# A change to a kernel

A Trainium2 kernel in Tile for eight cores. Each change is traced through the code before it is run; then its result is given, and at the end why.

## The inputs

From the reference program:

~~~python
D_MODEL = 1024
BATCH = 1
SEQ = 512
DEPTH = 1
GRID_W = 64
CTX_LEN = 256
MLA_HEADS = 8
QK_NOPE = 64
QK_ROPE = 32
QK_HEAD = QK_NOPE + QK_ROPE
V_HEAD = 64
Q_LORA = 256
KV_LORA = 128
AXIS_DIM = QK_ROPE // 2
ROPE_BASE = 10000.0
Q_BLOCK = 128
MLA_WIDTH = MLA_HEADS * V_HEAD
GMLP_GROUPS = 8
GMLP_GROUP_DIM = 64
GMLP_WIDTH = GMLP_GROUPS * GMLP_GROUP_DIM
CHUNK = 128
D_MIX = MLA_WIDTH + GMLP_WIDTH
KV_COLS = KV_LORA + QK_ROPE
Q_START = KV_COLS
U_START = KV_COLS + Q_LORA
V_START = U_START + GMLP_WIDTH
IN_COLS = V_START + GMLP_WIDTH
D_FF = 2816
N_MOD = 9
EPS = 1e-6
kernel_name = "hymba_mla_gmlp_macaron_dit_layer"
_drawn_inputs = setup_float32
def setup_float32(seed: int = 0) -> dict:
    key = jax.random.key(0)
    ks = jax.random.split(key, 26)
    f32 = jnp.float32
    def dense(k, shape, fan_in, gain=1.0):
        return jax.random.normal(k, shape, f32) * (gain * fan_in ** -0.5)
    def gain_vec(k, shape):
        return 1.0 + 0.02 * jax.random.normal(k, shape, f32)
    L = DEPTH
    return {
        "x": jax.random.normal(ks[0], (BATCH, SEQ, D_MODEL), f32),
        "c": jax.random.normal(ks[1], (BATCH, D_MODEL), f32),
        "ctx": jax.random.normal(ks[2], (BATCH, CTX_LEN, D_MODEL), f32),
        "c_ctx": jax.random.normal(ks[3], (D_MODEL,), f32),
        "w_ada": dense(ks[4], (L, D_MODEL, N_MOD * D_MODEL), D_MODEL, 0.5),
        "b_ada": 0.02 * jax.random.normal(ks[5], (L, N_MOD * D_MODEL), f32),
        "norm1_w": gain_vec(ks[6], (L, D_MODEL)),
        "ffn1_w1": dense(ks[7], (L, D_MODEL, D_FF), D_MODEL),
        "ffn1_w3": dense(ks[8], (L, D_MODEL, D_FF), D_MODEL),
        "ffn1_w2": dense(ks[9], (L, D_FF, D_MODEL), D_FF),
        "norm2_w": gain_vec(ks[10], (L, D_MODEL)),
        "w_in": dense(ks[11], (L, D_MODEL, IN_COLS), D_MODEL),
        "q_a_norm_w": gain_vec(ks[12], (L, Q_LORA)),
        "w_uq": dense(ks[13], (L, Q_LORA, MLA_HEADS * QK_HEAD), Q_LORA),
        "kv_a_norm_w": gain_vec(ks[14], (L, KV_LORA)),
        "w_ukv": dense(ks[15], (L, KV_LORA, MLA_HEADS * (QK_NOPE + V_HEAD)), KV_LORA),
        "q_norm_w": gain_vec(ks[16], (L, QK_HEAD)),
        "k_norm_w": gain_vec(ks[17], (L, QK_HEAD)),
        "v_norm_w": gain_vec(ks[18], (L, GMLP_GROUPS, GMLP_GROUP_DIM)),
        "w_s": dense(ks[19], (L, GMLP_GROUPS, CHUNK, CHUNK), CHUNK),
        "b_s": gain_vec(ks[20], (L, GMLP_GROUPS, CHUNK)),
        "w_out": dense(ks[21], (L, D_MIX, D_MODEL), D_MIX),
        "norm3_w": gain_vec(ks[22], (L, D_MODEL)),
        "ffn2_w1": dense(ks[23], (L, D_MODEL, D_FF), D_MODEL),
        "ffn2_w3": dense(ks[24], (L, D_MODEL, D_FF), D_MODEL),
        "ffn2_w2": dense(ks[25], (L, D_FF, D_MODEL), D_FF),
    }
def setup_float32(seed=0):
    import zlib
    import numpy as np
    out = dict(_drawn_inputs(seed))
    spreads = {}
    factors = {'ctx': 8.0,
     'c_ctx': 2.791,
     'b_ada': 2.837,
     'norm1_w': 8.0,
     'norm2_w': 8.0,
     'q_a_norm_w': 30.691,
     'w_uq': 2.962,
     'kv_a_norm_w': 35.809,
     'q_norm_w': 26.722,
     'k_norm_w': 30.375,
     'v_norm_w': 34.678,
     'b_s': 34.398,
     'norm3_w': 37.916}
    for name, (base, spread) in spreads.items():
        noise = np.random.default_rng([zlib.crc32(name.encode()), seed]).standard_normal(out[name].shape)
        drawn = base * np.exp(spread * noise) if base else spread * noise
        out[name] = __import__('jax').numpy.asarray(drawn.astype(out[name].dtype))
    for name, factor in factors.items():
        out[name] = (out[name] * factor).astype(out[name].dtype)
    return out
def setup_inputs():
    return {k: jnp.asarray(v).astype(jnp.bfloat16) for k, v in setup_float32(0).items()}
~~~

## The kernel

This version passes the check below.

~~~python
import numpy as np
import concourse.bass as bass
from concourse import mybir
BF = mybir.dt.bfloat16
F32 = mybir.dt.float32
FH = mybir.dt.float16
I32 = mybir.dt.int32
ALU = mybir.AluOpType
ACT = mybir.ActivationFunctionType
X = mybir.AxisListType.X
RG = [list(range(8))]
EPS = 1e-6
GSC = 1.0 / 64
RSS = 10.20185195878799
RSR, RSB, RSC = 2.5264356169986852, -1.675414360244762, 2.767891360046134
CORES = ("core_a", "core_b", "hbm")
def input_shard_spec():
    return {
        "ffn1_w1": (None, None, CORES),
        "ffn1_w3": (None, None, CORES),
        "ffn1_w2": (None, CORES, None),
        "ffn2_w1": (None, None, CORES),
        "ffn2_w3": (None, None, CORES),
        "ffn2_w2": (None, CORES, None),
        "w_uq": (None, None, CORES),
        "w_ukv": (None, None, CORES),
        "w_s": (None, CORES, None, None),
        "b_s": (None, CORES, None),
        "v_norm_w": (None, CORES, None),
    }
def rope_tables():
    rows = np.repeat(np.arange(8, dtype=np.float32), 64)
    cols = np.tile(np.arange(64, dtype=np.float32), 8)
    inv = (10000.0 ** (-np.arange(0, 16, 2, dtype=np.float32) / 16)).astype(np.float32)
    ar, ac = rows[:, None] * inv, cols[:, None] * inv
    ang = np.concatenate([ar, ar, ac, ac], axis=-1)
    sign = np.array(([-1.0] * 8 + [1.0] * 8) * 2, dtype=np.float32)
    cs = np.concatenate([np.cos(ang), np.sin(ang) * sign], axis=-1).astype(np.float32)
    return np.ascontiguousarray(cs.reshape(4, 128, 64).transpose(1, 0, 2))
PERM = [8 + i for i in range(8)] + list(range(8)) + [24 + i for i in range(8)] + [16 + i for i in range(8)]
SWAP = ((0, 8), (8, 0), (16, 24), (24, 16))
MT = [(0, 128), (128, 128), (256, 96)]
F = "fine"
def step(g):
    for v in g:
        if v is not F:
            return
def weave(main, *sides):
    for i, _ in enumerate(main):
        for start, g in sides:
            if i >= start:
                step(g)
def drain(*gens):
    live = list(gens)
    while live:
        live = [g for g in live if next(g, "end") != "end"]
def seq(*gens):
    for g in gens:
        yield from g
def pause(n):
    for _ in range(n):
        yield
def kernel(tc, ins, outs):
    nc = tc.nc
    with tc.manual_schedule(), \
            tc.sbuf_pool(name="sb", bufs=1) as sb, \
            tc.tile_pool(name="wk", bufs=2) as wk, \
            tc.tile_pool(name="dr", bufs=1, space=bass.MemoryType.DRAM) as dr, \
            tc.tile_pool(name="ps", bufs=2, space=bass.MemoryType.PSUM) as ps:
        body(tc, nc, ins, outs[0], sb, wk, dr, ps)
def body(tc, nc, ins, out, sb, wk, dr, ps):
    V, S, T, P, Q = nc.vector, nc.scalar, nc.tensor, nc.gpsimd, nc.sync
    def mk(name, shape, dt=BF):
        return sb.tile(shape, dt, name=name)
    def up_ps():
        return ps.tile([128, 2, 256], F32, tag="up", bufs=3, name="up")
    def dn_ps():
        return ps.tile([128, 512], F32, tag="dn", bufs=2, name="dn")
    def ms_ps(shape, dt=F32):
        return ps.tile(shape, dt, tag="ms", bufs=3, name="ms")
    mall1 = mk("mall1", [128, 8, 2, 2], F32)
    mall2 = mk("mall2", [128, 8, 7, 2], F32)
    rc1 = [[mk(f"rc1_{c}{t}", [128, 8, 128], FH) for t in range(2)] for c in range(3)]
    rc2 = [[mk(f"rc2_{c}{t}", [128, 8, 128]) for t in range(2)] for c in range(2)]
    rc3 = [mk(f"rc3_{c}", [128, 8, 128]) for c in range(4)]
    rc3 = [[t[:]] for t in rc3[:3]] + [[rc3[3][0:64], rc3[3][64:128]]]
    latA = [mk(f"latA{c}", [128, 2 if c == 0 else 4, 8, 32], FH) for c in range(3)]
    h2A = [mk(f"h2A{c}", [128, 8, 8, 32], FH) for c in range(2)]
    h3A = [[mk(f"h3A{c}{h}", [128, 8, 4, 32]) for h in range(2)] for c in range(2)]
    outS = [[mk(f"outS{c}{h}", [128, 512 if c == 3 else 1024]) for h in range(2 if c == 3 else 1)] for c in range(4)]
    rc3s = sum(rc3, [])
    shared = [mall1, mall2, *sum(rc1 + rc2 + h3A + outS, []), *latA, *h2A]
    ccm = tc.collective(replica_groups=RG, shared_outs=[t[:] for t in shared] + rc3s, sems=len(shared) + len(rc3s))
    cc = ccm.__enter__()
    slot = {id(t): s for t, s in zip(shared + rc3s, cc.sems)}
    def send(t, d, s, **kw):
        return cc.remote_dma_broadcast_einops(d, s, remote_sem=slot[id(t)], **kw)
    def arrive(t, n):
        cc.wait_inc(slot[id(t)], n, acquire=[t if any(t is a for a in rc3s) else t[:]])
    A2A = dict(rearrange="R (S p) (c e) -> S (c p) R e", sizes=dict(p=16, e=128))
    cvec = mk("cvec", [16, 128])
    nvec = mk("nvec", [24, 128])
    def ldvec(dst, i, n, q=Q):
        a = ins[n]
        a = a.rearrange("(o d) -> o d", o=1) if len(a.shape) == 1 else a
        q.dma_start(out=dst[i * 8:(i + 1) * 8, :], in_=a[0].rearrange("(t p) -> t p", p=128))
    xt = [mk(f"xt{c}", [128, 2, 1024]) for c in range(3)]
    xsrc = [ins["ctx"][0], ins["x"][0][0:256], ins["x"][0][256:512]]
    def ldx(c, ts=(0, 1)):
        for t in ts:
            Q.dma_start(out=xt[c][:, t, :], in_=xsrc[c].rearrange("(r t p) d -> t r p d", r=8, t=2)[t])
    ldx(0)
    ldvec(cvec, 0, "c", S)
    ldvec(cvec, 1, "c_ctx", S)
    tiny = mk("tiny", [1, 2], F32)
    V.memset(tiny[:], 0.0)
    def preload(func):
        S.activation(tiny[:, 1:2], tiny[:, 0:1], func)
    preload(ACT.Silu)
    spq = Q.partition_id()
    wada = ins["w_ada"][0].rearrange("(k p) f -> p k f", p=128)
    wa1 = mk("wa1", [128, 8, 256])
    wa2 = wk.tile([128, 8, 896], BF, tag="big", bufs=1, name="wa2")
    Q.dma_start(out=wa1[:], in_=wada[:, :, 0:2048].rearrange("p k (r f) -> r p k f", r=8)[bass.ds(spq, 1)].rearrange("r p k f -> (r p) k f"))
    bada1 = mk("bada1", [1, 256])
    bada2 = mk("bada2", [1, 896])
    Q.dma_start(out=bada1[:], in_=ins["b_ada"][:, 0:2048].rearrange("o (r f) -> r o f", r=8)[bass.ds(spq, 1)].rearrange("r o f -> (r o) f"))
    identf = mk("identf", [128, 128], F32)
    V.memset(identf[:], 1.0)
    P.affine_select(out=identf[:], in_=identf[:], compare_op=ALU.is_equal, fill=0.0, base=0, pattern=[[-1, 128]], channel_multiplier=1)
    for i, n in enumerate(["norm1_w", "norm2_w", "norm3_w"]):
        ldvec(nvec, i, n)
    w13 = [(mk("w1_1", [128, 8, 352])[:], mk("w3_1", [128, 8, 352])[:], mk("w2_1", [128, 3, 1024])[:])]
    def ldw(q, f, n):
        w = w13[f - 1][n]
        if n < 2:
            src = ins[f"ffn{f}_w{(1, 3)[n]}"][0].rearrange("(k p) f -> p k f", p=128)
            for k in (0, 4) if f == 2 else ():
                q.dma_start(out=w[:, k:k + 4], in_=src[:, k:k + 4])
            if f == 1:
                q.dma_start(out=w, in_=src)
        else:
            w2d = ins[f"ffn{f}_w2"][0]
            q.dma_start(out=w[:, 0:2, :], in_=w2d[0:256].rearrange("(k p) d -> p k d", p=128))
            q.dma_start(out=w[0:96, 2, :], in_=w2d[256:352])
    ldw(Q, 1, 0)
    scr = dr.tile([16, 1], F32, name="scr")
    gates = [0]
    def hold(ap):
        i = gates[0]
        gates[0] += 1
        Q.dma_start(out=scr[i:i + 1, :], in_=ap)
    ident = mk("ident", [128, 128])
    V.tensor_copy(ident[:], identf[:])
    identh = mk("identh", [128, 128], FH)
    V.tensor_copy(identh[:], identf[:])
    ones = mk("ones", [128, 64], FH)
    V.memset(ones[:], 1.0)
    warm = mk("warm", [128, 256], FH)
    V.memset(warm[:], 0.0)
    hilo = mk("hilo", [1, 2, 2])
    V.memset(hilo[:, :, 0:1], 1.0)
    V.memset(hilo[:, :, 1:2], 0.0)
    scf = mk("scf", [128, 2, 8], F32)
    sc = mk("sc", [128, 8, 2, 2])
    def rsqrt(xs, shape, tag):
        y, z, u, w = (wk.tile(shape, F32, tag=tag + c, name=tag + c) for c in "yzuw")
        V.tensor_scalar(y[:].bitcast(I32), xs.bitcast(I32), -0.5, float(0x5F3759DF - 2**31), ALU.mult, ALU.add)
        yield F
        if len(shape) == 2:
            for i in range(shape[1]):
                V.scalar_tensor_tensor(z[:, i:i + 1], y[:, i:i + 1], y[:, i:i + 1], xs[:, i:i + 1], ALU.mult, ALU.mult)
        else:
            V.tensor_tensor(z[:], y[:], y[:], ALU.mult)
            yield F
            V.tensor_tensor(z[:], z[:], xs, ALU.mult)
        yield F
        V.scalar_tensor_tensor(u[:], z[:], RSB, z[:], ALU.add, ALU.mult)
        V.scalar_tensor_tensor(w[:], z[:], -RSR, y[:], ALU.add, ALU.mult)
        yield F
        V.scalar_tensor_tensor(y[:], u[:], RSC, w[:], ALU.add, ALU.mult)
        yield F
        return y
    def fill(n, own=False):
        w = dn_ps()[:, 0:256] if own else up_ps()[:, 0, :]
        for _ in range(n):
            T.matmul(w, identh[:], warm[:], start=True, stop=True)
    kT = mk("kT", [97, 768], FH)
    qT = mk("qT", [97, 512], FH)
    vaug = mk("vaug", [128, 6, 65])
    negm = mk("negm", [128, 4, 97])
    P.memset(kT[96:97, :], 1.0)
    P.memset(vaug[:], 1.0)
    P.memset(negm[:], 0.0)
    lats = [mk(f"lat{c}", [128, 2 if c == 0 else 4, 32], FH) for c in range(3)]
    for l in lats:
        P.memset(l[:], 0.0)
    pv = ms_ps([128, 40], BF)
    fill(2)
    T.transpose(pv[:, 0:16], cvec[:], ident[0:16, 0:16])
    S.activation(scf[:], pv[:, 0:16].rearrange("p (v t) -> p v t", v=2), ACT.Silu)
    scv = sc[:].rearrange("p t v h -> p v t h")
    V.tensor_copy(scv[:, :, :, 0], scf[:])
    V.tensor_tensor(scv[:, :, :, 1], scf[:], scv[:, :, :, 0], ALU.subtract)
    nw = mk("nw", [128, 3, 8], F32)
    mloc1 = mk("mloc1", [128, 2, 2], F32)
    mloc2 = mk("mloc2", [128, 7, 2], F32)
    def ada(n, w, b, dst, mall):
        pm = ms_ps([128, n, 2, 2])
        for i in range(n):
            for k in range(8):
                T.matmul(pm[:, i], w[:, k, i * 128:(i + 1) * 128], sc[:, k], start=(k == 0), stop=False)
            T.matmul(pm[:, i], b[:, i * 128:(i + 1) * 128], hilo[:], start=False, stop=True)
            if i % 2 == 1 and n > 2:
                yield
        V.tensor_reduce(dst[:], pm[:], X, ALU.add)
        arrive(mall, send(mall, mall[:].rearrange("p r m v -> p r (m v)"), dst[:].rearrange("p m v -> p (m v)"), repeat="R p f -> S p R f"))
        yield
    A1 = mk("A1", [128, 8, 2], F32)
    B1 = mk("B1", [128, 8, 2], F32)
    def mod(mall, i):
        return mall[:].rearrange("p r m v -> p (r m) v")[:, i * 8:(i + 1) * 8, :]
    held = []
    hT = [mk(f"hT{c}", [128, 8, 256], FH) for c in range(3)]
    xns = {}
    def pre_sq(ch):
        ss = wk.tile([128, 2], F32, tag="pss", name="pss")
        junk2 = wk.tile([128, 1024], BF, tag="part", bufs=4, name="junk2")
        d = 1 if ch == 0 else 0
        V.scalar_tensor_tensor(junk2[:], xt[ch][:, d, :], 1.0, xt[ch][:, d, :], ALU.mult, ALU.mult, accum_out=ss[:, d:d + 1])
        junk = wk.tile([128, 1024], BF, tag="pjunk", bufs=1, name="pjunk")
        S.activation(junk[:], xt[ch][:, 1 - d, :], ACT.Square, accum_out=ss[:, 1 - d:2 - d])
        return ss
    def pre_xn(ch, ss):
        m = wk.tile([128, 2], F32, tag="pm", name="pm")
        V.tensor_scalar(m[:], ss[:], RSS / 1024, RSS * EPS, ALU.mult, ALU.add)
        r = yield from rsqrt(m[:], [128, 2], "pn")
        yield
        xn = xt[ch][:].bitcast(FH)
        for t in range(2):
            V.tensor_scalar(xn[:, t, :], xt[ch][:, t, :], r[:, t:t + 1], None, ALU.mult)
        return xn
    def pre_tr(xn, q):
        pt = ms_ps([128, 4, 256], FH)
        for c in range(4):
            for t in range(2):
                T.transpose(pt[:, c, t * 128:(t + 1) * 128], xn[:, t, (q * 4 + c) * 128:(q * 4 + c + 1) * 128], identh[:])
        return pt
    def pre_mod(ch, pt, q, c):
        v, e = 1 if ch == 0 else 0, q * 4 + c
        if q:
            V.tensor_scalar(hT[ch][:, e, :], pt[:, c, :], A1[:, e, v:v + 1], B1[:, e, v:v + 1], ALU.mult, ALU.add)
        else:
            S.activation(hT[ch][:, e, :], pt[:, c, :], ACT.Identity, bias=B1[:, e, v:v + 1], scale=A1[:, e, v:v + 1])
    def pre(ch):
        ss = pre_sq(ch)
        if ch:
            yield from pause(2)
        xn = yield from pre_xn(ch, ss)
        if ch:
            yield from pause(2)
            for q in range(2):
                pt = pre_tr(xn, q)
                for c in range(4):
                    pre_mod(ch, pt, q, c)
                yield
        else:
            yield
            pts = [pre_tr(xn, q) for q in range(2)]
            yield
            for c in range(4):
                for q in range(2):
                    pre_mod(ch, pts[q], q, c)
    def part_mm(pd, lhs_list, w_list, n, js):
        last = len(lhs_list) - 1
        for j in js:
            T.matmul(pd, lhs_list[j], w_list[j][:, n * 512:(n + 1) * 512], start=(j == 0), stop=(j == last))
    def part_out(lhs_list, w_list, pt, n, act=True, up=False):
        pd = up_ps()[:].rearrange("p a b -> p (a b)") if up else dn_ps()[:]
        part_mm(pd, lhs_list, w_list, n, range(len(lhs_list)))
        if n == 0 or act:
            S.copy(pt[:, n * 512:(n + 1) * 512], pd)
        else:
            V.tensor_copy(pt[:, n * 512:(n + 1) * 512], pd)
    KORD = (0, 1, 4, 2, 5, 3, 6, 7)
    def ffn(f, rhs, dst, kouter=None):
        w1, w3, w2 = w13[f - 1]
        dt = FH if f == 1 else BF
        gs = []
        pus = [up_ps() for _ in MT] if kouter else []
        if kouter:
            for i, k in enumerate(kouter):
                for pu, (m0, m) in zip(pus, MT):
                    T.matmul(pu[0:m, 0, :], w1[:, k, m0:m0 + m], rhs(k), start=(i == 0), stop=(i == 7))
                if i in (2, 5, 7):
                    yield
        for j, (m0, m) in enumerate(MT):
            pu = pus[j] if kouter else up_ps()
            for a, w in ((0, w1), (1, w3))[1 if kouter else 0:]:
                for k in range(8):
                    T.matmul(pu[0:m, a, :], w[:, k, m0:m0 + m], rhs(k), start=(k == 0), stop=(k == 7))
                if a == 0:
                    yield
            s = wk.tile([128, 256], F32, tag="silu", bufs=2, name="silu")
            S.activation(s[0:m, :], pu[0:m, 0, :], ACT.Silu)
            g = wk.tile([128, 256], dt, tag=f"g{j}", bufs=2, name=f"g{j}")
            V.scalar_tensor_tensor(g[0:m, :], pu[0:m, 1, :], GSC if f == 1 else 1.0, s[0:m, :], ALU.mult, ALU.mult)
            gs.append(g)
            held.append(s)
            yield
        for t in range(2):
            pt = wk.tile([128, 1024], dt, tag="part", bufs=4, name="part")
            inc, buf = 0, dst(t)
            lhs = [g[0:m, t * 128:(t + 1) * 128] for g, (_, m) in zip(gs, MT)]
            ws = [w2[0:m, j, :] for j, (_, m) in enumerate(MT)]
            if t == 0:
                pds = [dn_ps(), dn_ps()]
                for n in range(2):
                    part_mm(pds[n][:], lhs, ws, n, (0, 1))
                yield
            for n in range(2):
                if t == 0:
                    part_mm(pds[n][:], lhs, ws, n, (2,))
                    if f == 2 and n:
                        V.tensor_copy(pt[:, n * 512:(n + 1) * 512], pds[n][:])
                    else:
                        S.copy(pt[:, n * 512:(n + 1) * 512], pds[n][:])
                elif n and dst(0) is rc3[2]:
                    for h, pd in enumerate((dn_ps(), dn_ps())):
                        cs_ = slice(512 + 256 * h, 768 + 256 * h)
                        for j in range(3):
                            T.matmul(pd[:, 0:256], lhs[j], ws[j][:, cs_], start=(j == 0), stop=(j == 2))
                        (S.copy if h else V.tensor_copy)(pt[:, cs_], pd[:, 0:256])
                else:
                    part_out(lhs, ws, pt, n, up=n == 0)
                if f == 2:
                    bn = buf[n % len(buf)]
                    inc += send(bn, bn if len(buf) == 2 else bn[n * 64:(n + 1) * 64], pt[:, n * 512:(n + 1) * 512], **A2A)
                    if n == 1 or len(buf) == 2:
                        arrive(bn, inc)
                        inc = 0
                elif n == 1:
                    arrive(buf, send(buf, buf[:], pt[:], **A2A))
                if t or n:
                    yield
    def ffn1(ch):
        return ffn(1, lambda k: hT[ch][:, k, :], lambda t: rc1[ch][t], KORD if ch == 0 else None)
    def ffn2(qc):
        return ffn(2, lambda k: h3A[qc][k // 4][:, :, k % 4, :].rearrange("e r (t p) -> e t r p", t=2), lambda t: rc3[2 * qc + t],
                   range(8) if qc == 0 else None)
    xg0 = pre(0)
    step(xg0)
    fill(11)
    drain(ada(2, wa1, bada1, mloc1, mall1))
    step(xg0)
    T.transpose(pv[:, 16:40], nvec[:], ident[0:24, 0:24])
    V.tensor_copy(nw[:], pv[:, 16:40].rearrange("p (m t) -> p m t", m=3))
    fill(5)
    hold(mloc1[0:1, 0, 0:1])
    ldw(Q, 1, 1)
    ldx(1)
    ldw(Q, 1, 2)
    Q.dma_start(out=wa2[:], in_=wada[:, :, 2048:9216].rearrange("p k (r f) -> r p k f", r=8)[bass.ds(spq, 1)].rearrange("r p k f -> (r p) k f"))
    Q.dma_start(out=bada2[:], in_=ins["b_ada"][:, 2048:9216].rearrange("o (r f) -> r o f", r=8)[bass.ds(spq, 1)].rearrange("r o f -> (r o) f"))
    ldx(2)
    wukv = mk("wukv", [128, 128])
    Q.dma_start(out=wukv[:], in_=ins["w_ukv"][0])
    wuq = mk("wuq", [128, 2, 96])
    Q.dma_start(out=wuq[:], in_=ins["w_uq"][0].rearrange("(k p) f -> p k f", p=128))
    nrm = mk("nrm", [128, 3])
    Q.dma_start(out=nrm[:, 0:1], in_=ins["kv_a_norm_w"].rearrange("o p -> p o"))
    Q.dma_start(out=nrm[:, 1:3], in_=ins["q_a_norm_w"].rearrange("o (k p) -> p (o k)", p=128))
    qkn = mk("qkn", [96, 2])
    Q.dma_start(out=qkn[:, 0:1], in_=ins["q_norm_w"].rearrange("o p -> p o"))
    Q.dma_start(out=qkn[:, 1:2], in_=ins["k_norm_w"].rearrange("o p -> p o"))
    qkw = mk("qkw", [128, 2, 32])
    Q.dma_start(out=qkw[:, 0, :], in_=ins["q_norm_w"][0:1, 64:96].to_broadcast([128, 32]))
    Q.dma_start(out=qkw[:, 1, :], in_=ins["k_norm_w"][0:1, 64:96].to_broadcast([128, 32]))
    ipn = np.zeros((32, 64), np.float32)
    ipn[np.arange(32), np.arange(32)] = 1
    ipn[np.array(PERM), 32 + np.arange(32)] = 1
    ipt = nc.inline_tensor(ipn, name="ipt")
    ipf = mk("ipf", [32, 64], F32)
    Q.dma_start(out=ipf[:], in_=ipt[:])
    cst = nc.inline_tensor(rope_tables(), name="ropetab")
    cs = mk("cs", [128, 4, 64], F32)
    Q.dma_start(out=cs[:], in_=cst[:])
    wv = mk("wv", [128, 64])
    Q.dma_start(out=wv[:], in_=ins["v_norm_w"][0].to_broadcast([128, 64]))
    bs = mk("bs", [128, 1])
    Q.dma_start(out=bs[:], in_=ins["b_s"][0].rearrange("o p -> p o"))
    wsn = mk("wsn", [128, 128])
    Q.dma_start(out=wsn[:], in_=ins["w_s"][0, 0])
    xres = mk("xres", [128, 6, 128])
    for j in range(6):
        v = (ins["ctx"][0] if j < 2 else ins["x"][0]).rearrange("(h r t p) (c e) -> h t r c p e", r=8, p=16, t=2, e=128)
        v = v[0 if j < 2 else j // 2 - 1, j % 2]
        Q.dma_start(out=xres[:, j, :], in_=v[bass.ds(spq, 1)].rearrange("r c p e -> (r c) p e"))
    bmt = nc.inline_tensor(np.kron(np.ones((8, 8), np.float32), np.eye(16, dtype=np.float32)), name="bmt")
    Bm = mk("Bm", [128, 128], F32)
    Q.dma_start(out=Bm[:], in_=bmt[:])
    step(xg0)
    V.scalar_tensor_tensor(A1[:], mod(mall1, 1), 1.0, nw[:, 0, :].unsqueeze(2).to_broadcast([128, 8, 2]), ALU.add, ALU.mult)
    V.tensor_copy(B1[:], mod(mall1, 0))
    drain(xg0)
    pr1, ada2 = pre(1), ada(7, wa2, bada2, mloc2, mall2)
    weave(ffn1(0), (2, pr1))
    drain(pr1)
    seln = np.zeros((2, 7, 8, 10, 8, 16), np.float16)
    for n, (v, i) in enumerate([(1, 0), (1, 2), (1, 1), (0, 0), (0, 2), (0, 1), (0, 5), (0, 4), (0, 3), (0, 6)]):
        for c in range(8):
            seln[v, i, c, n, c] = 1
    selt = nc.inline_tensor(seln.reshape(112, 10, 128), name="selt")
    sel = mk("sel", [112, 10, 128], FH)
    Q.dma_start(out=sel[:], in_=selt[:])
    win = ins["w_in"][0].rearrange("(k p) f -> p k f", p=128)
    wlat = mk("wlat", [128, 8, 416])
    wuv = mk("wuv", [128, 8, 2, 64])
    wo = mk("wo", [128, 1024])
    def mix_loads():
        hold(mloc2[0:1, 0, 0:1])
        Q.dma_start(out=wlat[:], in_=win[:, :, 0:416])
        win_uv = win[:, :, 416:1440].rearrange("p k (a r e) -> r p k a e", a=2, e=64)
        for a in range(2):
            Q.dma_start(out=wuv[:, :, a, :], in_=win_uv[bass.ds(spq, 1), :, :, a, :].rearrange("r p k e -> (r p) k e"))
        wod = ins["w_out"][0].rearrange("(a r e) d -> r a e d", a=2, e=64)
        for a in range(2):
            Q.dma_start(out=wo[a * 64:(a + 1) * 64, :], in_=wod[bass.ds(spq, 1), a].rearrange("r e d -> (r e) d"))
        yield
    def ffn2_loads():
        hold(MG[0:1, 0, 0:1])
        big = wk.tile([128, 8704], BF, tag="big", bufs=1, name="big2")
        w13.append((big[:, 0:2816].rearrange("p (k f) -> p k f", k=8), big[:, 2816:5632].rearrange("p (k f) -> p k f", k=8),
                    big[:, 5632:8704].rearrange("p (k f) -> p k f", k=3)))
        for n in range(3):
            ldw(Q, 2, n)
        yield
    MN = ["G1c", "A2c", "B2c", "G1x", "A2x", "B2x", "A3", "B3"]
    MG = mk("MG", [128, 8, 128], F32)
    CM = mk("CM", [128, 2, 7, 8], F32)
    CT = mk("CT", [112, 128], FH)
    def mods2():
        for v in range(2):
            P.tensor_copy(CM[:, v], mall2[:].rearrange("p r m v -> p (r m) v")[:, :, v].rearrange("p (i c) -> p i c", c=8))
        for i, n in ((2, 1), (5, 2)):
            P.tensor_scalar(CM[:, :, i, :], CM[:, :, i, :], 1.0, None, ALU.add)
            P.tensor_tensor(CM[:, :, i, :], CM[:, :, i, :], nw[:, n, :].unsqueeze(1).to_broadcast([128, 2, 8]), ALU.mult)
        P.tensor_scalar(CM[:, :, 0, :], CM[:, :, 0, :], 0.5 / GSC, None, ALU.mult)
        P.tensor_scalar(CM[:, 0, 6, :], CM[:, 0, 6, :], 0.5, None, ALU.mult)
        yield
        pc = ms_ps([112, 128])
        T.transpose(pc[:], CM[:].rearrange("p v i c -> p (v i c)"), identf[:])
        S.copy(CT[:], pc[:])
        yield
        yield from batch(0)
        yield from batch(1)
    def batch(b):
        pg = ms_ps([128, 4, 128])
        for i in range(4):
            T.matmul(pg[:, i, :], sel[:, 4 * b + i, :], CT[:], start=True, stop=True)
        S.copy(MG[:, 4 * b:4 * b + 4, :], pg[:])
        yield
    def gate_into(i, ws, pre=0):
        for n in range(2):
            pg = up_ps()[:].rearrange("p a b -> p (a b)") if n else dn_ps()[:]
            for _ in range(pre):
                T.matmul(pg[:, 0:256], identh[:], warm[:], start=True, stop=True)
            for c in range(4):
                T.matmul(pg[:, c * 128:(c + 1) * 128], sel[:, 8 + i, (4 * n + c) * 16:(4 * n + c) * 16 + 1].to_broadcast([112, 128]), CT[:], start=True, stop=True)
            S.copy(hT[0][:, 4 * i + 2 * n:4 * i + 2 * n + 2, :].rearrange("p a b -> p (a b)"), pg)
        for w in ws:
            P.tensor_tensor(w, w, hT[0][0:w.shape[0], 4 * i:4 * i + 4, :].rearrange("p a b -> p (a b)"), ALU.mult)
    def M(n):
        return MG[:, MN.index(n), :]
    def bc2(n):
        return M(n).unsqueeze(1).to_broadcast([128, 2, 128])
    x1 = [mk(f"x1_{c}", [128, 2, 128], F32) for c in range(3)]
    x2 = [mk(f"x2_{c}", [128, 2, 128], F32) for c in range(2)]
    h2 = [mk(f"h2_{c}", [128, 8, 32], FH) for c in range(3)]
    h3 = [mk(f"h3_{c}", [128, 8, 32]) for c in range(2)]
    def front(recv, idt, dst, gate, res, split=False):
        ss = wk.tile([128, 2], F32, tag="ss", name="ss")
        for t in range(2):
            pr = ms_ps([128, 128])
            for r in range(8):
                T.matmul(pr[:], idt[:], recv[t][:, r, :], start=(r == 0), stop=(r == 7))
            if gate:
                V.tensor_tensor(dst[:, t, :], pr[:], M(gate), ALU.mult)
                yield F
            V.tensor_tensor(dst[:, t, :], dst[:, t, :] if gate else pr[:], res[:, t, :], ALU.add)
            yield F
            junk = wk.tile([128, 128], BF, tag=f"junk{t}", name="junk")
            if t == 0:
                S.activation(junk[:], dst[:, t, :], ACT.Square, accum_out=ss[:, t:t + 1])
                if split:
                    yield
            else:
                V.scalar_tensor_tensor(junk[:], dst[:, t, :], 1.0, dst[:, t, :], ALU.mult, ALU.mult, accum_out=ss[:, t:t + 1])
        return ss
    def norm_T(x, ss, A, B, dst, dt, idt, fills=()):
        xa = wk.tile([128, 2, 128], F32, tag="xa", name="xa")
        V.tensor_tensor(xa[:], x, bc2(A), ALU.mult)
        yield from pause(2)
        if fills:
            fills[0]()
        pst = ms_ps([128, 2])
        T.matmul(pst[:], Bm[:], ss[:], start=True, stop=True)
        if fills:
            fills[1]()
        m = wk.tile([128, 2], F32, tag="m", name="m")
        V.tensor_scalar(m[:], pst[:], RSS / 1024, RSS * EPS, ALU.mult, ALU.add)
        yield F
        r = yield from rsqrt(m[:], [128, 2], "rn")
        hn = wk.tile([128, 2, 128], dt, tag="hn", name="hn")
        for t in range(2):
            V.scalar_tensor_tensor(hn[:, t, :], xa[:, t, :], r[:, t:t + 1], M(B), ALU.mult, ALU.add)
        yield from pause(2)
        for t in range(2):
            pt = ms_ps([128, 8, 16], dt)
            T.transpose(pt[:].rearrange("e c p -> e (c p)"), hn[:, t, :], idt[:])
            if t and fills:
                fills[2]()
            S.copy(dst[:, :, t * 16:(t + 1) * 16], pt[:])
        yield
    def owner1(ch):
        v = "c" if ch == 0 else "x"
        ss = yield from front(rc1[ch], identh, x1[ch], "G1" + v, xres[:, 2 * ch:2 * ch + 2, :], ch == 2)
        yield from norm_T(x1[ch][:], ss, "A2" + v, "B2" + v, h2[ch][:], FH, identh, fills=(lambda: fill(2), lambda: (step(g0g), gate_into(0, [wo[:]], 3)), lambda: fill(3)) if ch == 2 else ())
        ms = [(0, 128)] + ([] if ch == 0 else [(160, 128), (288, 128)]) + [(128, 32)]
        pl = ms_ps([128, 4, 32])
        for i, (o, m) in enumerate(ms):
            for k in range(8):
                T.matmul(pl[0:m, i, :], wlat[:, k, o:o + m], h2[ch][:, k, :], start=(k == 0), stop=(k == 7))
        n = len(ms)
        V.tensor_copy(lats[ch][:, 0:n - 1, :], pl[:, 0:n - 1, :])
        V.tensor_copy(lats[ch][0:32, n - 1, :], pl[0:32, n - 1, :])
        arrive(latA[ch], send(latA[ch], latA[ch][:], lats[ch][:], repeat="R e m p -> S e m R p"))
        if ch == 1:
            yield
        if ch:
            arrive(h2A[ch - 1], send(h2A[ch - 1], h2A[ch - 1][:], h2[ch][:], repeat="R e c p -> S e c R p"))
        yield
    ip = mk("ip", [32, 64], FH)
    nrmf = mk("nrmf", [128, 3], F32)
    wukvn = mk("wukvn", [128, 128], FH)
    wuqn = mk("wuqn", [128, 2, 128], FH)
    qk96 = mk("qk96", [96, 2], F32)
    TQ = mk("TQ", [128, 4, 64], F32)
    TK = mk("TK", [128, 4, 64], F32)
    wvf = mk("wvf", [128, 64], F32)
    bsf = mk("bsf", [128, 1], F32)
    wsT = mk("wsT", [128, 128])
    mixT = mk("mixT", [128, 512])
    sgp = mk("sgp", [128, 4, 128])
    def small():
        P.tensor_copy(ip[:], ipf[:])
        P.tensor_copy(nrmf[:], nrm[:])
        P.tensor_scalar(wukvn[:], wukv[:], nrmf[:, 0:1], None, ALU.mult)
        P.memset(qk96[:], 1.0)
        P.tensor_copy(qk96[0:64, :], qkn[0:64, :])
        P.tensor_scalar(qk96[:, 0:1], qk96[:, 0:1], float(96 ** -0.5), None, ALU.mult)
        for k in range(2):
            P.tensor_scalar(wuqn[:, k, 0:96], wuq[:, k, :], nrmf[:, k + 1:k + 2], None, ALU.mult)
        for (d, s) in SWAP:
            P.tensor_copy(wuqn[:, :, 96 + d:104 + d], wuqn[:, :, 64 + s:72 + s])
    def tables():
        for i, tb in ((1, TK), (0, TQ)):
            wp = mk(f"wp{i}", [128, 64], F32)
            P.tensor_copy(wp[:, 0:32], qkw[:, i, :])
            for (d, s) in SWAP:
                P.tensor_copy(wp[:, 32 + d:40 + d], qkw[:, i, s:s + 8])
            P.tensor_tensor(tb[:], cs[:], wp[:].unsqueeze(1).to_broadcast([128, 4, 64]), ALU.mult)
            yield
        P.tensor_copy(wvf[:], wv[:])
        P.tensor_copy(bsf[:], bs[:])
        pw = ms_ps([128, 128], BF)
        T.transpose(pw[:], wsn[:], ident[:])
        S.copy(wsT[:], pw[:])
        yield
    small()
    ow0 = seq(ada2, mix_loads(), pause(2), mods2(), owner1(0))
    pr2 = pre(2)
    sml = tables()
    weave(ffn1(1), (0, ow0), (2, pr2))
    drain(pr2)
    def head(ch):
        q = ch > 0
        nm = 4 if q else 2
        la = latA[ch][:].rearrange("e m r p -> e m (r p)")
        sq = wk.tile([128, 3, 256], BF, tag="sqL", name="sqL")
        if q:
            V.tensor_tensor(sq[:, 0, :], la[:, 0, :], la[:, 0, :], ALU.mult)
            S.activation(sq[:, 1:3, :], la[:, 1:3, :], ACT.Square)
        else:
            S.activation(sq[:, 0, :], la[:, 0, :], ACT.Square)
        pk = dn_ps() if q else ms_ps([128, 512])
        kv = pk[:, 0:256].rearrange("p (t f) -> p t f", t=2)
        pe = pk[:, 256:384].rearrange("p (t f) -> p t f", t=2)
        st = ms_ps([128, 2, 2]) if q else pk[:, 384:388].rearrange("p (j t) -> p j t", t=2)
        if q:
            pq = up_ps()
            qq = pq[:, 0, :].rearrange("p (t f) -> p t f", t=2)
        for t in range(2):
            sl = slice(t * 128, t * 128 + 128)
            T.matmul(kv[:, t, :], la[:, 0, sl], wukvn[:], start=True, stop=True)
            T.matmul(pe[:, t, :], la[0:32, nm - 1, sl], ip[:], start=True, stop=True)
            if q:
                for k in range(2):
                    T.matmul(qq[:, t, :], la[:, 1 + k, sl], wuqn[:, k, :], start=(k == 0), stop=(k == 1))
        if ch == 1:
            fill(3)
        for t in range(2):
            sl = slice(t * 128, t * 128 + 128)
            T.matmul(st[:, 0, t:t + 1], sq[:, 0, sl], ones[:, 0:1], start=True, stop=True)
            if q:
                for k in range(2):
                    T.matmul(st[:, 1, t:t + 1], sq[:, 1 + k, sl], ones[:, 0:1], start=(k == 0), stop=(k == 1))
        kt = wk.tile([128, 2, 96], FH, tag="kt", name="kt")
        t1 = wk.tile([128, 2, 64], F32, tag="t1", name="t1")
        if q:
            qt = wk.tile([128, 2, 96], FH, tag="qt", name="qt")
            t2 = wk.tile([128, 2, 64], F32, tag="t2", name="t2")
        def rope():
            if q:
                V.tensor_tensor(t1[:], pe, TK[:, 2 * (ch - 1):2 * ch, :], ALU.mult)
                yield F
                V.tensor_tensor(t2[:], qq[:, :, 64:128], TQ[:, 2 * (ch - 1):2 * ch, :], ALU.mult)
                yield F
                V.tensor_tensor(t1[:, :, 0:32], t1[:, :, 0:32], t1[:, :, 32:64], ALU.add)
                yield F
                V.tensor_tensor(t2[:, :, 0:32], t2[:, :, 0:32], t2[:, :, 32:64], ALU.add)
            else:
                V.tensor_tensor(t1[:, :, 0:32], pe[:, :, 0:32], qkw[:, 1, :].unsqueeze(1).to_broadcast([128, 2, 32]), ALU.mult)
        n = 4 if q else 3
        sm = wk.tile([128, 3, 2], F32, tag="sm", name="sm")
        XX = wk.tile([128, 4, 2], F32, tag="XX", name="XX")
        e = wk.tile([128, 6, 2], F32, tag="XE", name="XE")
        s2 = wk.tile([128, 2, 96], F32, tag="s2", name="s2")
        junk2 = wk.tile([128, 96], F32, tag="hjunk2", name="hjunk2")
        S.activation(s2[:, :, 0:64], kv[:, :, 0:64], ACT.Square)
        S.activation(s2[:, :, 64:96], pe[:, :, 0:32], ACT.Square)
        if q:
            for t in range(2):
                S.activation(junk2[:], qq[:, t, 0:96], ACT.Square, accum_out=sm[:, 2, t:t + 1])
        if ch == 2:
            yield
        rg = rope()
        next(rg, None)
        next(rg, None)
        if ch == 1:
            yield
        drain(rg)
        V.tensor_reduce(sm[:, 0, :], s2[:, :, 0:64], X, ALU.add)
        V.tensor_reduce(sm[:, 1, :], s2[:, :, 64:96], X, ALU.add)
        yield F
        V.tensor_scalar(e[:, 0, :], st[:, 0, :], RSS / 128 / 96, RSS * EPS / 96, ALU.mult, ALU.add)
        yield F
        V.tensor_scalar(e[:, 5, :], sm[:, 1, :], RSS / 96, RSS * EPS, ALU.mult, ALU.add)
        yield F
        V.tensor_scalar(XX[:, 2, :], st[:, 0, :], RSS / 128, RSS * EPS, ALU.mult, ALU.add)
        yield F
        V.reciprocal(e[:, 1, :], e[:, 0, :])
        yield F
        if q:
            V.tensor_scalar(e[:, 3, :], st[:, 1, :], RSS * EPS / 256, RSS * EPS * EPS, ALU.mult, ALU.add)
            yield F
        V.scalar_tensor_tensor(e[:, 2, :], sm[:, 1, :], 96 * EPS, e[:, 0, :], ALU.add, ALU.mult)
        yield F
        V.tensor_tensor(e[:, 4, :], sm[:, 0, :], e[:, 1, :], ALU.mult)
        yield F
        V.scalar_tensor_tensor(XX[:, 0, :], sm[:, 0, :], RSS / 96, e[:, 2, :], ALU.mult, ALU.add)
        yield F
        V.scalar_tensor_tensor(XX[:, 1, :], e[:, 4, :], (RSS / 96) ** 2, e[:, 5, :], ALU.mult, ALU.add)
        yield F
        if q:
            V.scalar_tensor_tensor(XX[:, 3, :], sm[:, 2, :], RSS / 96, e[:, 3, :], ALU.mult, ALU.add)
            yield F
        yield
        Y = yield from rsqrt(XX[:, 0:n, :], [128, n, 2], f"rh{n}")
        def sc2(i, w):
            return Y[:, i, :].unsqueeze(2).to_broadcast([128, 2, w])
        V.tensor_tensor(kt[:, :, 0:64], kv[:, :, 0:64], sc2(0, 64), ALU.mult)
        yield F
        V.tensor_tensor(kt[:, :, 64:96], t1[:, :, 0:32], sc2(1, 32), ALU.mult)
        yield F
        if q:
            V.tensor_tensor(qt[:, :, 0:64], qq[:, :, 0:64], sc2(3, 64), ALU.mult)
            yield F
            V.tensor_tensor(qt[:, :, 64:96], t2[:, :, 0:32], sc2(3, 32), ALU.mult)
        yield from pause(2)
        pT = ms_ps([96, 2, 128], FH)
        for t in range(2):
            T.transpose(pT[:, t, :], kt[:, t, :], identh[:])
        S.activation(kT[0:96, ch * 256:(ch + 1) * 256], pT[:].rearrange("p t f -> p (t f)"), ACT.Copy, scale=qk96[:, 1:2])
        if q:
            pT2 = ms_ps([96, 2, 128], FH)
            for t in range(2):
                T.transpose(pT2[:, t, :], qt[:, t, :], identh[:])
            V.tensor_scalar(qT[0:96, (ch - 1) * 256:ch * 256], pT2[:].rearrange("p t f -> p (t f)"), qk96[:, 0:1], None, ALU.mult)
        V.tensor_tensor(vaug[:, 2 * ch:2 * ch + 2, 0:64], kv[:, :, 64:128], sc2(2, 64), ALU.mult)
        yield
    def gmlp(qc):
        ha = h2A[qc][:].rearrange("e c r p -> e c (r p)")
        uv = ms_ps([128, 2, 128])
        for t in range(2):
            for k in range(8):
                T.matmul(uv[:, t, :], ha[:, k, t * 128:t * 128 + 128], wuv[:, k, :, :].rearrange("p a e -> p (a e)"), start=(k == 0), stop=(k == 7))
        yield
        ge = wk.tile([128, 2, 128], F32, tag="ge", name="ge")
        S.activation(ge[:], uv[:], ACT.Gelu_apprx_tanh)
        s2 = wk.tile([128, 2, 64], F32, tag="gs2", name="gs2")
        S.activation(s2[:], ge[:, :, 64:128], ACT.Square)
        yield
        sm = wk.tile([128, 2], F32, tag="gsm", name="gsm")
        V.tensor_reduce(sm[:], s2[:], X, ALU.add)
        yield F
        V.tensor_scalar(sm[:], sm[:], RSS / 64, RSS * EPS, ALU.mult, ALU.add)
        yield F
        r = yield from rsqrt(sm[:], [128, 2], "rg")
        yield
        vn = wk.tile([128, 2, 64], BF, tag="vn", name="vn")
        for t in range(2):
            V.scalar_tensor_tensor(vn[:, t, :], ge[:, t, 64:128], r[:, t:t + 1], wvf[:], ALU.mult, ALU.mult)
            yield F
        sp = ms_ps([128, 2, 64])
        for t in range(2):
            T.matmul(sp[:, t, :], wsT[:], vn[:, t, :], start=True, stop=True)
        yield
        for t in range(2):
            V.scalar_tensor_tensor(sgp[:, 2 * qc + t, 64:128], sp[:, t, :], bsf[:], ge[:, t, 0:64], ALU.add, ALU.mult)
            yield F
    ow1, h0g = owner1(1), head(0)
    weave(ffn1(2), (0, ffn2_loads()), (0, sml), (0, ow0), (4, ow1), (8, h0g))
    drain(ow0)
    drain(ow1)
    h1g, g0g, g1g, o2g = head(1), gmlp(0), gmlp(1), owner1(2)
    step(o2g)
    fill(3)
    step(o2g)
    drain(h0g)
    step(h1g)
    next(h1g)
    step(o2g)
    for _ in range(5):
        next(o2g)
        next(h1g)
        next(h1g)
    step(o2g)
    step(h1g)
    step(h1g)
    step(o2g)
    step(o2g)
    preload(ACT.Gelu_apprx_tanh)
    step(o2g)
    step(h1g)
    step(h1g)
    w2g = w13[1][2]
    gate_into(1, [w2g[:, 0, :], w2g[:, 1, :], w2g[0:96, 2, :]])
    mxs = wk.tile([128, 4, 2], F32, tag="mxs", bufs=1, name="mxs")
    def scores_old(qc, t):
        i = 2 * qc + t
        p1 = ms_ps([128, 512]) if t else dn_ps()
        T.matmul(p1[:], qT[0:96, i * 128:(i + 1) * 128], kT[0:96, 0:512], start=True, stop=True)
        yield
        V.tensor_reduce(mxs[:, i, 0:1], p1[:], X, ALU.max)
    def scores_new(qc):
        p2 = up_ps()
        for t in range(2):
            i = 2 * qc + t
            T.matmul(p2[:, t, :], qT[0:96, i * 128:(i + 1) * 128], kT[0:96, 512:768], start=True, stop=True)
        yield
        V.tensor_reduce(mxs[:, 2 * qc:2 * qc + 2, 1], p2[:], X, ALU.max)
    def neg_max(qc):
        V.tensor_reduce(negm[:, 2 * qc:2 * qc + 2, 96:97], mxs[:, 2 * qc:2 * qc + 2, :], X, ALU.max, negate=True)
    def put_max(qc):
        pm = ms_ps([97, 2, 128])
        for t in range(2):
            T.matmul(pm[:, t, :], negm[:, 2 * qc + t, :], ident[:], start=True, stop=True)
        dst, src = qT[96:97, qc * 256:(qc + 1) * 256], pm[96:97].rearrange("p t f -> p (t f)")
        if qc == 0:
            S.copy(dst, src)
        else:
            V.tensor_copy(dst, src)
    pTs = [wk.tile([128, 6, 256], BF, tag="pT", name="pT") for _ in range(2)]
    def expo(qc, j):
        qs = slice(qc * 256, (qc + 1) * 256)
        pp = up_ps()
        for a in range(2):
            k = 2 * j + a
            T.matmul(pp[:, a, :], kT[:, k * 128:(k + 1) * 128], qT[:, qs], start=True, stop=True)
        S.activation(pTs[qc][:, 2 * j:2 * j + 2, :], pp[:], ACT.Exp)
    def values(qc):
        po = ms_ps([128, 2, 65])
        for t in range(2):
            for k in range(6):
                T.matmul(po[:, t, :], pTs[qc][:, k, t * 128:(t + 1) * 128], vaug[:, k, :], start=(k == 0), stop=(k == 5))
        yield
        rs = wk.tile([128, 2], F32, tag="rs", name="rs")
        V.reciprocal(rs[:], po[:, :, 64])
        yield F
        for t in range(2):
            V.tensor_scalar(sgp[:, 2 * qc + t, 0:64], po[:, t, 0:64], rs[:, t:t + 1], None, ALU.mult)
    def finish(qc):
        qs = slice(qc * 256, (qc + 1) * 256)
        pm = ms_ps([128, 2, 128], BF)
        for t in range(2):
            T.transpose(pm[:, t, :], sgp[:, 2 * qc + t, :], ident[:])
        yield
        V.tensor_copy(mixT[:, qs].rearrange("m (t r p) -> m r t p", t=2, r=8), pm[:].rearrange("m a (r t p) -> m (a r) t p", r=4, t=2))
        if qc == 0:
            fill(2)
    def project(qc):
        for t in range(2):
            pt = wk.tile([128, 1024], BF, tag="part", bufs=4, name="part")
            for n in range(2):
                part_out([mixT[:, (2 * qc + t) * 128:(2 * qc + t + 1) * 128]], [wo[:]], pt, n, act=qc == 1, up=n and qc == 0)
                yield F
            arrive(rc2[qc][t], send(rc2[qc][t], rc2[qc][t][:], pt[:], **A2A))
            yield
    def owner2(qc):
        ss = yield from front(rc2[qc], ident, x2[qc], None, x1[qc + 1], qc == 0)
        yield from norm_T(x2[qc][:], ss, "A3", "B3", h3[qc][:], BF, ident, fills=(lambda: None, lambda: (step(prj1), fill(9)), lambda: fill(3)) if qc == 0 else ())
        for h, buf in enumerate(h3A[qc]):
            arrive(buf, send(buf, buf[:].rearrange("e r c p -> e r (c p)"), h3[qc][:, 4 * h:4 * h + 4, :].rearrange("e c p -> e (c p)"), repeat="R p f -> S p R f"))
        yield
    step(g0g)
    so0, so1 = scores_old(0, 0), scores_old(0, 1)
    step(so0)
    step(so1)
    drain(so0)
    fill(2)
    h2g = head(2)
    step(h2g)
    drain(so1)
    step(h2g)
    step(g1g)
    step(g1g)
    preload(ACT.Exp)
    for _ in range(5):
        next(h2g)
        next(g0g)
    fill(20)
    step(h2g)
    step(h2g)
    step(h2g)
    vals0 = values(0)
    sc0, sc1, sc2, sc3 = scores_new(0), scores_new(1), scores_old(1, 0), scores_old(1, 1)
    step(sc0)
    step(sc1)
    step(sc2)
    fill(4)
    drain(sc0)
    neg_max(0)
    put_max(0)
    step(sc3)
    drain(sc1)
    drain(sc2)
    drain(sc3)
    neg_max(1)
    expo(0, 0)
    fill(2, True)
    expo(0, 1)
    fill(3, True)
    put_max(1)
    expo(0, 2)
    fill(3, True)
    step(g0g)
    next(g0g)
    next(g0g)
    expo(1, 0)
    step(g0g)
    next(g1g)
    next(g1g)
    next(g0g)
    next(g0g)
    step(vals0)
    next(g1g)
    next(vals0)
    next(g1g)
    drain(vals0)
    expo(1, 1)
    fill(4)
    next(g1g)
    finish0 = finish(0)
    step(finish0)
    expo(1, 2)
    step(g1g)
    next(g1g)
    next(g1g)
    drain(finish0)
    step(g1g)
    drain(g1g)
    drain(project(0))
    preload(ACT.Silu)
    o20, o21 = owner2(0), owner2(1)
    drain(values(1))
    fill(4)
    drain(finish(1))
    prj1 = project(1)
    step(o20)
    step(prj1)
    step(o20)
    next(prj1)
    def owner3(i, h=0):
        qc, t = i // 2, i % 2
        n = len(rc3[i])
        ps_ = slice(h * 64, h * 64 + 128 // n)
        pr = ms_ps([128, 128])
        for r in range(8):
            T.matmul(pr[:], ident[ps_, :], rc3[i][h][:, r, :], start=(r == 0), stop=(r == 7))
        ob = wk.tile([128, 128], BF, tag="ob", name="ob")
        V.tensor_tensor(ob[ps_, :], pr[ps_, :], x2[qc][ps_, t, :], ALU.add)
        buf = outS[i][h]
        arrive(buf, send(buf, buf[:].rearrange("q (c e) -> q c e", e=128), ob[ps_, :], repeat="R (c p) e -> S (R p) c e", sizes=dict(p=16, e=128)))
        ov = out[0].rearrange("(h r t p) d -> h t r p d", r=8, t=2, p=16)[qc, t]
        Q.dma_start(out=ov[:, :, h * 512:h * 512 + 1024 // n], in_=buf[:])
        yield
    drain(o20)
    step(o21)
    fill(2)
    weave(ffn2(0), (0, o21))
    drain(o21)
    weave(ffn2(1), (1, owner3(0)), (3, owner3(1)))
    drain(owner3(2))
    drain(owner3(3))
    drain(owner3(3, 1))
    ccm.__exit__(None, None, None)
~~~

## The check

Each version is built for the chip and then run in the instruction-level simulator with its race detector on. The run must end, and the outputs must be finite and agree with the reference within bounds. A version can fail by a data race, a semaphore race, a deadlock, NaN or inf, wrong values, a read of memory that it has not written, or a refusal by the build. The simulator fills memory that was never written with NaN and refuses most reads of bytes that still belong to an earlier tile. Tile gives a tile its slot at its first write; tiles of one tag take their slots in the order in which the code first writes them, while other ready work may be reordered; a deadlock over slots is found when the kernel is built.

## Change 1, to the kernel above

~~~diff
--- before.py
+++ after.py
@@ -341,7 +341,7 @@
                         inc = 0
                 elif n == 1:
                     arrive(buf, send(buf, buf[:], pt[:], **A2A))
-                if t or n:
+                if n:
                     yield
     def ffn1(ch):
         return ffn(1, lambda k: hT[ch][:, k, :], lambda t: rc1[ch][t], KORD if ch == 0 else None)
~~~

### Trace

1. One hunk, inside `ffn`, in the `for t` / `for n` loop: `if t or n:` becomes `if n:`. The yield after (t=1, n=0) disappears. No shape, index, bank or tag is edited. What alters is how often each `weave` steps its side generators, hence the program order of the sides' work: `MG`, `CT`, `latA`, and PSUM tag `ms`.

2. Yield counts. For `ffn` with `kouter=None`, each of three `MT` entries yields twice (after `a == 0` and at the end), giving 6. The `t == 0` block adds 1 after the first `part_mm` calls. The tail formerly yielded at (0,1), (1,0), (1,1), so 10 in total; now at (0,1), (1,1), so 9. With `kouter`, the counts are 3 + 3 + 1 + 3 = 10 before and 9 now. `weave` advances main once, then each side whose start is at most i, so every side loses one step per weave.

3. First weave, `weave(ffn1(0), (2, pr1))`: does `pr1` finish? `drain(pr1)` follows directly, so all of `hT[1]` is written before `ffn1(1)` begins. That place closes.

4. Second weave, `weave(ffn1(1), (0, ow0), (2, pr2))`: `ffn1(1)` has `kouter=None`, because `KORD` goes only to `ch == 0`; so i runs 0 to 8. `pr2` is drained afterwards; `ow0` is not drained until after the third weave. How far does `ow0` get in 9 steps?

5. `ow0 = seq(ada2, mix_loads(), pause(2), mods2(), owner1(0))`. `ada2` has n=7 and yields at i=1, 3, 5 and at the end: steps 1 to 4. `mix_loads` is step 5. `pause(2)` gives steps 6 and 7. `mods2` yields after the `CM` work (step 8) and after `S.copy(CT[:], pc[:])` (step 9). `batch(0)`, which issues `S.copy(MG[:, 4 * b:4 * b + 4, :], pg[:])` with b=0, is step 10; `batch(1)` is step 11. None of these yields is `F`, so `step` returns at each one. `ada2` is created before the first weave but is not stepped there.

6. Before the change the weave made 10 steps, and its last step was exactly `batch(0)`. Now it makes 9 and stops after `CT` is copied. `MG` has been allocated by `mk` but no instruction has written it.

7. Third weave: `weave(ffn1(2), (0, ffn2_loads()), (0, sml), (0, ow0), ...)`. Does anything write `MG` before `ffn2_loads` runs? Between the weaves only `drain(pr2)` runs, and `pre(2)` writes `hT[2]`, `xt[2]` in place and scratch tiles. At i=0 main emits `ffn1(2)` matmuls, then the sides run in tuple order. `ffn2_loads` comes first and issues `hold(MG[0:1, 0, 0:1])`, that is `Q.dma_start(out=scr[i:i + 1, :], in_=ap)`. `ow0` takes step 10, the first write of `MG`, two places later in the same iteration.

8. Could the dependency tracking still place the write first? It is derived from access history in program order: at the `hold` there is no earlier writer of `MG`, so the copy from `batch(0)` becomes a later write that follows the read. A search for another writer of `MG` finds only `batch`, whose sole calls are in `mods2`. The 4 bytes read at partition 0 are therefore never-written memory on every schedule.

9. Could this harm an output instead? `scr` is read by nothing, so the value itself reaches no result; the offence is the read.

10. Remaining places. `ow0` in the third weave takes steps 10 to 18: `batch(0)` at i=0, `batch(1)` at i=1, and the `latA[0]` send and `arrive` at i=7. `h0g` starts at i=8, after that arrival, and is drained later. `ow1` starts at i=4, after both batches, and is drained. `sml` needs three steps and gets nine. In the later weaves `o21` is drained; `owner3(0)` and `owner3(1)` need one step each from starts 1 and 3. These places close.

11. Weighing: the only fault found is the `MG` read ahead of its first write, fixed by step counts (9 against the required 10) and independent of timing. The forecast is a failure on a read of never-written memory, met at the DMA in `ffn2_loads`.

Verdict before the run: it reads memory that it has not written, or goes out of bounds (chance of passing: 3 in 100).

### Result

The version read memory that it had not written, or went out of bounds.

~~~text
concourse.bass_interp.WorkerFailure: Worker process crashed during simulation: 1 (exit code 1), 2 (exit code 1), 3 (exit code 1), 4 (exit code 1), 5 (exit code 1), 6 (exit code 1), 7 (exit code 1), 8 (exit code 1)
Worker 1 raised RuntimeError: Attempt to read data for sbuf tensor MG_483 (id: 112) accessed memory that's uninitialized
(The other workers' errors are in this exception's `raised`, and on stderr.)
~~~

## Trying a fix

Steps 5 to 8 already found this fault: the message's uninitialized `MG_483` is `MG`, read by `hold(MG[0:1, 0, 0:1])` before `batch(0)` writes it. One `step(ow0)` after the second weave supplies the lost tenth step and keeps the removed yield removed.

~~~diff
--- before.py
+++ after.py
@@ -583,4 +583,5 @@
     sml = tables()
     weave(ffn1(1), (0, ow0), (2, pr2))
+    step(ow0)
     drain(pr2)
     def head(ch):
~~~

`batch(0)` now writes `MG` before `ffn2_loads` reads it. In the third weave `ow0` takes steps 11 to 19, so `latA[0]` is announced at i=6, before `h0g` at i=8. The remaining risk is `ms` slots: `h0g` gets one step instead of two while holding `pk`, but the tiles allocated between `pk` and `drain(h0g)` stay `pl` and two `pr`. Every other side generator is drained or needs few steps, so a pass is likely. Chance of passing: 91 in 100.

The patched version passed the check.

The run confirms that writing `MG` before `ffn2_loads` clears the refusal and that no later fault appears in the check; the patched version was not run on a chip. The patch cures the fault with one step and keeps the yield removed in every `ffn` call. The pass shows that the patched version has no deadlock over slots, but it does not test the reasoning about `pk` by itself. Placing `(0, ow0)` before `(0, ffn2_loads())` is another place to mend, untested.

## Why change 1 failed

The deciding rule is the check's: a `dma_start` read of SBUF bytes that nothing has written is refused. Tile takes the order of two accesses from the program, so it cannot make a read wait for a write issued later. Only the count of main yields put the write first before the change.

On a chip the four bytes go to `scr`, which nothing reads, so that read spoils no output. The hold would no longer delay the second FFN's weights, and `big2` still shares its slot with `wa2` under Tile's ordering.

The trace in hindsight. The forecast was right. Steps 5 to 7 decided it. The count of 9 for both kinds of `ffn` holds: 6 + 1 + 2 and 3 + 3 + 1 + 2. Step 10's `latA[0]` send at i=7 also holds for the failing version: steps 10 and 11 are the batches, four yields in `norm_T` from its two `pause(2)` and one at its end follow, and `front` yields only `F` there, so the send falls in step 17. In the patched version step 17 falls at i=6, also before `h0g` starts at i=8. No second fault was named, and the pass of the patched version shows none in the check.

To carry over. When a yield is removed from a generator that paces others through `weave`, recount the steps each side gets, and check that in program order the bytes of each buffer are still written before every read of them, whether that read is in a side, in the main generator or after the weave.
